# A change to a kernel

A Trainium2 kernel in Tile. Each change is traced through the code before it is run; then its result is given, and at the end why.

## The inputs

From the reference program:

~~~python
D_MODEL = 1024
BATCH = 1
SEQ = 512
DEPTH = 1
DEC_BATCH = 8
DEC_SEQ = 4
PAST_LEN = 4096
PAGE_SIZE = 128
N_META = 16
D_MIX = D_MODEL
D_MLSTM = D_MIX // 2
D_LRU = D_MIX - D_MLSTM
MLSTM_HEADS = 4
MLSTM_HEAD_DIM = D_MLSTM // MLSTM_HEADS
LRU_BLOCKS = 8
LRU_BLOCK_DIM = D_LRU // LRU_BLOCKS
CONV_WIDTH = 4
LRU_C = 8.0
CHUNK = 64
D_FF = ((8 * D_MODEL // 3 + 127) // 128) * 128
EPS = 1e-6
SPLITS = [D_MLSTM, 2 * D_MLSTM, 3 * D_MLSTM, 4 * D_MLSTM, 4 * D_MLSTM + MLSTM_HEADS,
          4 * D_MLSTM + 2 * MLSTM_HEADS, 4 * D_MLSTM + 2 * MLSTM_HEADS + D_LRU]
D_IN = 4 * D_MLSTM + 2 * MLSTM_HEADS + 2 * D_LRU
kernel_name = "hymba_mlstm_rglru_macaron_step"
~~~

## The kernel

This version passes the check below. Parts that the changes do not touch are left out, as marked.

~~~python
from contextlib import ExitStack
import concourse.bass as bass
import concourse.tile as tile
from concourse import mybir
from concourse._compat import with_exitstack
F32 = mybir.dt.float32
F32R = mybir.dt.float32r
AF = mybir.ActivationFunctionType
ALU = mybir.AluOpType
PSUM = bass.MemoryType.PSUM
P = 128
KD = 8
KF = 22
T = 560
C16 = 16
TQ = T - C16
NP = 528
NB = 8
H = 4
EPS = 1e-6
NEG = -1e30
G1, GM, G2, GF = 0, 8, 16, 24
# ... lines 23 to 28 left out
GL = 68
CS = 72
# ... lines 31 to 33 left out
WO = (0, 512, 912, 1184, 1328, 1344)
WTOT = 1376
T0 = (16, 128, 256, 384, 512)
KROWS = (128, 128, 128, 128, 16, 32)
# ... lines 38 to 40 left out
def hymba_step(ctx, tc, xT, wgu1, wdn1, win, wout, wgu2, wdn2, consts, small, c0t, wrg,
# ... lines 42 to 44 left out
    cst = ctx.enter_context(tc.tile_pool(name="cst", bufs=1))
    xsp = ctx.enter_context(tc.tile_pool(name="xsp", bufs=1))
    wp = ctx.enter_context(tc.tile_pool(name="wp", bufs=3))
    tp = ctx.enter_context(tc.tile_pool(name="tp", bufs=5))
    psm = ctx.enter_context(tc.tile_pool(name="psm", bufs=3, space=PSUM))
    psa = ctx.enter_context(tc.tile_pool(name="psa", bufs=2, space=PSUM))
    chunks = []
    def ff_chunks(wgu, wdn):
        for f in range(KF):
            chunks.append((wgu[f, 0], 1024))
            chunks.append((wgu[f, 1], 1024))
        for d in range(KD):
            for c, n in ((0, 1024), (1024, 1024), (2048, 768)):
                chunks.append((wdn[d, :, c:c + n], n))
    ff_chunks(wgu1, wdn1)
    for i in range(25):
        chunks.append((win[i], 1024))
    for d in range(KD):
        chunks.append((wout[d], 1024))
    ff_chunks(wgu2, wdn2)
# ... lines 65 to 93 stand in the diff
    def mm_tile(name="ps"):
        return psm.tile([P, 2, 512], F32, tag="mm", name=name)
    def aux_tile(name="aux"):
        return psa.tile([P, 512], F32, tag="aux", name=name)
    def halves(ap, n):
# ... lines 99 to 110 stand in the diff
    for n in (1024, 512, 128, 1):
        one_m[n] = cst.tile([P, P], F32, name=f"ones{n}")
# ... lines 113 to 134 stand in the diff
        def __init__(self, gcol, c0):
# ... lines 136 to 157 stand in the diff
            ps = mm_tile("psn")
# ... lines 159 to 209 stand in the diff
    act, dve, pool, pe = nc.scalar, nc.vector, nc.gpsimd, nc.tensor
    C, X, sm, om, osm, one_m = e["C"], e["X"], e["sm"], e["om"], e["osm"], e["one_m"]
    nm, n2 = e["nm"], e["n2"]
    mm_tile, aux_tile, halves = e["mm_tile"], e["aux_tile"], e["halves"]
# ... lines 214 to 219 stand in the diff
    pool.memset(ident, 0.0)
    pool.affine_select(out=ident, in_=ident, compare_op=ALU.not_equal, fill=1.0, base=0,
                       pattern=[[-1, P]], channel_multiplier=1)
    cmask = mp.tile([P, P], F32, name="cmask")
    pool.memset(cmask, 0.0)
    pool.affine_select(out=cmask, in_=cmask, compare_op=ALU.is_ge, fill=NEG, base=0,
                       pattern=[[1, P]], channel_multiplier=-1)
    smask = mp.tile([32, NB, 4], F32, name="smask")
    pool.memset(smask, 0.0)
    pool.affine_select(out=smask, in_=smask, compare_op=ALU.is_ge, fill=NEG, base=0,
# ... lines 230 to 245 stand in the diff
    pool.memset(keep[:, NP:].rearrange("p (a b) -> p a b", b=4)[:, :, 0:1], 0.0)
    lam = C[:, LAM:LAM + 4]
    lc = mp.tile([P, 8, 4], F32, name="lc")
    ab, ex, sp, nsp4, sp2, hba, hbx, lt = (lc[:, i, :] for i in range(8))
    act.activation(ab, lam, AF.Abs)
    act.activation(ex, ab, AF.Exp, scale=-1.0)
    log1p_series(dve, mp, ex, lt)
# ... lines 253 to 263 left out
        for hf in range(2):
            nc.scalar.dma_start(wrg[64 * hf:64 * hf + 64, g, :, 64 * hf:64 * hf + 64], e["wrg"][g, hf])
    ps = mm_tile("pgate")
# ... lines 267 to 275 left out
    dve.tensor_scalar(ig, ig, sm[:, 0:1], None, op0=ALU.add)
    act.activation(t2, gf, AF.Identity)
    dve.tensor_scalar(t2, t2, sm[:, 1:2], None, op0=ALU.add)
    act.activation(t1, t2, AF.Abs)
    act.activation(t1, t1, AF.Exp, scale=-1.0)
    act.activation(t1, t1, AF.Ln, bias=1.0)
    dve.scalar_tensor_tensor(lf, t2, 0.0, t1, op0=ALU.min, op1=ALU.subtract)
    def seq(ap, j):
        return ap[:, NP:T].rearrange("p (b j) -> p b j", j=4)[:, :, j]
# ... lines 285 to 291 stand in the diff
    dve.tensor_tensor_scan(mrow, d0, d1, 0.0, op0=ALU.add, op1=ALU.max)
    dve.tensor_tensor_scan(beta, keep, lf, 0.0, op0=ALU.mult, op1=ALU.add)
    A, Bc, E, WS = row("A"), row("Bc"), row("E"), row("WS")
    dve.tensor_tensor(A, beta, mrow, op=ALU.subtract)
    dve.tensor_tensor(Bc, ig, beta, op=ALU.subtract)
    act.activation(E, mrow, AF.Exp, scale=-1.0)
    dve.tensor_scalar(E, E, 1e17, None, op0=ALU.min)
    act.activation(E, E, AF.Square, scale=EPS ** 0.5)
    Wi = mp.tile([H, NB, 4], F32, name="Wi")
# ... lines 301 to 309 stand in the diff
    tot = beta[:, 0:384].rearrange("p (a b) -> p a b", b=P)[:, :, P - 1:P]
    dve.tensor_tensor(blk3(R1[:, :384], 3), blk3(Bc[:, :384], 3), tot.to_broadcast([H, 3, P]), op=ALU.add)
    dve.tensor_tensor(blk3(R23[:, :256], 2), blk3(R1[:, :256], 2),
                      tot[:, 1:3].to_broadcast([H, 2, P]), op=ALU.add)
    dve.tensor_scalar(R23[:, 256:384], R23[:, 0:128], beta[:, 383:384], None, op0=ALU.add)
    al = A[:, NP - 1:NP]
    dve.tensor_scalar(WS[:, 0:128], R23[:, 256:384], al, None, op0=ALU.add)
# ... lines 317 to 354 stand in the diff
        return ps
    def evac(ps, c0, scale=None, name="z"):
        n = (T - c0) // 2
        o = slot(name)
        ov, rv = halves(o[:, :T - c0], n), halves(r[:, c0:], n)
        if scale is None:
            dve.tensor_tensor(ov, ps[:, :, :n], rv, op=ALU.mult)
        else:
            dve.scalar_tensor_tensor(ov, ps[:, :, :n], scale, rv, op0=ALU.mult, op1=ALU.mult)
        return o
    hlru = [None] * 4
    lacc = mp.tile([P, TQ], F32, name="lacc")
# ... lines 367 to 381 stand in the diff
        xc = slot("xc")
        w = lambda j: C[:, CW + 4 * ct + j:CW + 4 * ct + j + 1]
# ... lines 384 to 389 stand in the diff
            for hf in range(2):
                pe.matmul(pz[:, hf, :292], wrg[:, g, ct, :], xc[:, hf * 292:hf * 292 + 292], start=True, stop=True)
            t = slot("th")
            act.activation(halves(t[:, :U], 292), pz[:, :, :292], AF.Tanh, bias=hb[:, ct:ct + 1], scale=0.5)
            th.append(t[:, :U])
        tr, ti = th
        a0, tt = slot("a0")[:, :U], slot("tt")[:, :U]
        act.activation(a0, tr, AF.Exp, bias=nsp4[:, ct:ct + 1], scale=nsp4[:, ct:ct + 1])
        act.activation(tt, tr, AF.Tanh, bias=sp2[:, ct:ct + 1], scale=sp2[:, ct:ct + 1])
# ... lines 399 to 409 left out
        pool.tensor_copy(start(ti), C[:, H0 + 8 * ct:H0 + 8 * ct + 8])
        hs = slot("hs")
        dve.tensor_tensor_scan(hs[:, :U], a0, ti, 0.0, op0=ALU.mult, op1=ALU.add)
        hlru[ct] = hs
        pool.tensor_copy(osm[:, O_HP + ct:O_HP + ct + 1], hs[:, NP - 1:NP])
        pool.tensor_copy(osm[:, O_HS + 8 * ct:O_HS + 8 * ct + 8], smp(hs, 3, 4)[:, :, 0])
        sq = slot("lsq") if ct else lacc
        act.activation(sq[:, :512], hs[:, C16:NP], AF.Square)
# ... lines 418 to 454 stand in the diff
                           cmask.unsqueeze(1).to_broadcast([P, 3, P]), op=ALU.add)
        pool.tensor_copy(Am[:, 496:512], Ab[:, 496:512])
        pool.tensor_tensor(Am[:16, 512:528], Ab[:16, 496:512], cmask[:16, :16], op=ALU.add)
        pool.tensor_tensor(Am[:32, 528:560], Ab[:32, 512:544], smask.rearrange("p b j -> p (b j)"), op=ALU.add)
        W = mp.tile([P, WTOT], F32, tag="W", name="W")
        def wexp(o, n, src, c, rows=P):
# ... lines 461 to 473 stand in the diff
            pe.matmul(dst, ks, qs, start=True, stop=True)
        score(pA[:, 0, :512], 0)
# ... lines 476 to 589 stand in the diff
def log1p_series(dve, mp, x, out):
    s = mp.tile([P, 3, 4], F32, name="l1p")
    z, z2, acc = s[:, 0, :], s[:, 1, :], s[:, 2, :]
    dve.tensor_scalar(z, x, 2.0, None, op0=ALU.add)
# ... lines 594 to 597 left out
    dve.tensor_scalar(acc, z2, 0.0, 2.0 / (2 * n + 1), op0=ALU.mult, op1=ALU.add)
    for k in range(n - 1, -1, -1):
        dve.tensor_tensor(acc, acc, z2, op=ALU.mult)
        dve.tensor_scalar(acc, acc, 2.0 / (2 * k + 1), None, op0=ALU.add)
    dve.tensor_tensor(out, acc, z, op=ALU.mult)
def kernel(**inputs):
# ... lines 604 to 608 left out
    def ff(gate, up, down):
        g, u = (w[0].reshape(KD, P, KF, P).transpose(2, 1, 0, 3).reshape(KF, 1, P, 1024) for w in (gate, up))
        dn = down[0].reshape(KF, P, KD, P).transpose(2, 1, 0, 3).reshape(KD, P, KF * P)
        return f(np.concatenate([g, u], axis=1)), f(dn)
    x = np.concatenate([a["meta_tokens"], a["x_prompt"][0], a["x_sample"].reshape(32, 1024)], axis=0)
    wi = a["w_in"][0]
# ... lines 615 to 625 stand in the diff
        return v.reshape(n, P).T
    consts = np.concatenate([
        vec(a["g_ff1"], 8), vec(a["g_mix"], 8), vec(a["g_ff2"], 8), vec(a["g_final"], 8),
        a["conv_w"][0].reshape(4, 4, P).transpose(2, 1, 0).reshape(P, 16),
        vec(a["conv_b"], 4), vec(a["b_rg_a"], 4), vec(a["b_rg_x"], 4), vec(a["lru_lambda"], 4),
        vec(a["g_mlstm_out"], 4), vec(a["g_lru_out"], 4),
        a["state_conv"][0].reshape(NB, 3, 4, P).transpose(3, 2, 0, 1).reshape(P, 96),
        a["state_lru_h"][0].reshape(NB, 4, P).transpose(2, 1, 0).reshape(P, 32),
        a["state_mlstm_n"][0].transpose(2, 1, 0).reshape(P, 32)], axis=1)
    bg = a["b_gates"][0]
    small = np.concatenate([bg[0:4, None], bg[4:8, None], a["state_mlstm_m"][0].T], axis=1)
    c0t = a["state_mlstm_C"][0].transpose(1, 3, 0, 2)
# ... lines 638 to 640 left out
    arrays = dict(xT=x.T.reshape(KD, P, T), wgu1=wgu1, wdn1=wdn1, win=win, wout=wout, wgu2=wgu2, wdn2=wdn2,
                  consts=consts, small=small, c0t=c0t, wrg=wrg)
# ... lines 643 to 651 left out
    yt = got["y"].reshape(1024, TQ).T
# ... lines 653 to 665 left out
~~~

## The check

Each version is built for the chip and then run in the instruction-level simulator with its race detector on. The run must end, and the outputs must be finite and agree with the reference within bounds. A version can fail by a data race, a semaphore race, a deadlock, NaN or inf, wrong values, a read of memory that it has not written, or a refusal by the build. The simulator fills memory that was never written with NaN and refuses most reads of bytes that still belong to an earlier tile. Tile gives a tile its slot at its first write; tiles of one tag take their slots in the order in which the code first writes them, while other ready work may be reordered; a deadlock over slots is found when the kernel is built. The race detector takes semaphore waits and drains, with what follows from them, as order. Queue order serves between TensorE's matmuls and transposes, except in the row-tile case below; on another engine it does not order a compute instruction's write after an earlier compute instruction's read, whatever the distance. It also counts as data races, when nothing orders them, two engines on one PSUM bank and 32-partition quadrant, reads included; two matmuls from different row tiles of one tiling mode into one bank and quadrant; and two Pool instructions in which different Q7 cores both read or both write the same 16 partitions, the cores being counted from each operand's start partition. A wait on an engine's compute instruction covers its earlier compute instructions. Most reads of SBUF or PSUM bytes last written under another tensor's name are refused, padding included.

## Change 1, to the kernel above

~~~diff
--- before.py
+++ after.py
@@ -65,29 +65,35 @@
     ready = {}
     state = {"emit": 0, "use": 0}
     AHEAD = 2
-    def prep(i):
-        src, n = chunks[i]
+    def w_tiles(i):
         raw = wp.tile([P, 1024], F32, tag="raw", name="raw")
-        nc.sync.dma_start(raw[:, :n], src)
         hi = wp.tile([P, 1024], F32R, tag="hi", name="whi")
         lo = wp.tile([P, 1024], F32R, tag="lo", name="wlo")
-        act.copy(hi[:, :n], raw[:, :n])
-        dve.tensor_tensor(lo[:, :n], raw[:, :n], hi[:, :n], op=ALU.subtract)
         ready[i] = (hi, lo)
+        return raw, hi, lo
+    def w_part(i, t, c, n):
+        raw, hi, lo = t
+        nc.sync.dma_start(raw[:, c:c + n], chunks[i][0][:, c:c + n])
+        act.copy(hi[:, c:c + n], raw[:, c:c + n])
+        dve.tensor_tensor(lo[:, c:c + n], raw[:, c:c + n], hi[:, c:c + n], op=ALU.subtract)
+    def prep_to(i):
+        while state["emit"] <= min(i, len(chunks) - 1):
+            j = state["emit"]
+            w_part(j, w_tiles(j), 0, chunks[j][1])
+            state["emit"] += 1
     def next_w():
         i = state["use"]
         state["use"] += 1
-        while state["emit"] <= min(i + AHEAD, len(chunks) - 1):
-            prep(state["emit"])
-            state["emit"] += 1
+        prep_to(i + AHEAD)
         return ready.pop(i)
-    def split_mm(ps, w, ks, xh, xl, c0, first, last, k0=0):
+    def split_mm(ps, w, ks, xh, xl, c0, first, last, hfs=(0, 1), wk=None):
         wh, wl = w
         n = (T - c0) // 2
         for j, k in enumerate(ks):
-            ws = slice((j + k0) * P, (j + k0 + 1) * P)
+            kk = k if wk is None else wk[j]
+            ws = slice(kk * P, (kk + 1) * P)
             for i, (a, b) in enumerate(((wh, xh), (wh, xl), (wl, xh))):
-                for hf in range(2):
+                for hf in hfs:
                     pe.matmul(ps[:, hf, :n], a[:, ws], b[k][:, c0 + hf * n:c0 + hf * n + n],
                               start=first and j == 0 and i == 0,
                               stop=last and j == len(ks) - 1 and i == 2)
@@ -99,12 +105,7 @@
         return ap.rearrange("p (a b) -> p a b", a=2, b=n)
     X = cst.tile([P, KD, T], F32, name="X")
     C = cst.tile([P, NCONST], F32, name="C")
-    nc.sync.dma_start(X[:, 0, :], xT[0])
-    nc.scalar.dma_start(C, consts)
-    for d in range(1, KD):
-        nc.sync.dma_start(X[:, d, :], xT[d])
     sm = cst.tile([H, 10], F32, name="sm")
-    nc.scalar.dma_start(sm, small)
     eps_c = cst.tile([P, 1], F32, name="eps_c")
     pool.memset(eps_c, EPS)
     one_m = {}
@@ -113,22 +114,18 @@
         pool.memset(one_m[n], 1.0 / n)
     osm = cst.tile([P, NOUT], F32, name="osm")
     om = cst.tile([H, 9], F32, name="om")
+    dum = cst.tile([P, 1], F32, name="dum")
     def new_xs():
         hi = [xsp.tile([P, T], F32R, tag=f"xh{k}", name=f"xh{k}") for k in range(KD)]
         lo = [xsp.tile([P, T], F32R, tag=f"xl{k}", name=f"xl{k}") for k in range(KD)]
         return hi, lo
-    def rsqrt_into(r, ps, n, pool_):
-        w = r.shape[-1]
-        v = pool_(name="rv")[:, :w]
-        act.activation(halves(v, n), ps[:, :, :n], AF.Identity, bias=eps_c)
-        act.activation(r, v, AF.Abs_reciprocal_sqrt)
-        newton(r, v, pool_)
-    def newton(r, v, pool_):
-        w = r.shape[-1]
-        t = pool_(name="rn")[:, :w]
-        dve.scalar_tensor_tensor(t, r, -0.5, v, op0=ALU.mult, op1=ALU.mult)
-        dve.tensor_tensor(t, t, r, op=ALU.mult)
+    def newton(r, v, t, c=0.0):
+        dve.scalar_tensor_tensor(t, v, c, r, op0=ALU.add, op1=ALU.mult)
+        dve.scalar_tensor_tensor(t, t, -0.5, r, op0=ALU.mult, op1=ALU.mult)
         dve.scalar_tensor_tensor(r, t, 1.5, r, op0=ALU.add, op1=ALU.mult)
+    def rsqrt(r, v, t):
+        act.activation(r, v, AF.Abs_reciprocal_sqrt, bias=eps_c)
+        newton(r, v, t, EPS)
     def tmp(name="tmp"):
         return tp.tile([P, T], F32, tag="t", name=name)
     class Norm:
@@ -136,22 +133,26 @@
             self.g, self.c0 = gcol, c0
             self.acc = cst.tile([P, T], F32, tag="acc", name="acc")
             self.r = cst.tile([P, T], F32, tag="r", name="r")
-            if gcol != GF:
-                self.hi, self.lo = new_xs()
-        def add(self, d):
+            self.hi, self.lo = new_xs()
+        def split(self, d):
             c0 = self.c0
             x = X[:, d, c0:]
-            if self.g != GF:
-                g = C[:, self.g + d:self.g + d + 1]
-                act.activation(self.hi[d][:, c0:], x, AF.Identity, scale=g)
-                dve.scalar_tensor_tensor(self.lo[d][:, c0:], x, g, self.hi[d][:, c0:].bitcast(F32),
-                                         op0=ALU.mult, op1=ALU.subtract)
+            g = C[:, self.g + d:self.g + d + 1]
+            act.activation(self.hi[d][:, c0:], x, AF.Identity, scale=g)
+            dve.scalar_tensor_tensor(self.lo[d][:, c0:], x, g, self.hi[d][:, c0:].bitcast(F32),
+                                     op0=ALU.mult, op1=ALU.subtract)
+        def square(self, d):
+            c0 = self.c0
+            x = X[:, d, c0:]
             if d == 0:
                 act.activation(self.acc[:, c0:], x, AF.Square)
             else:
                 s = tmp("sq")
                 act.activation(s[:, c0:], x, AF.Square)
                 pool.tensor_tensor(self.acc[:, c0:], self.acc[:, c0:], s[:, c0:], op=ALU.add)
+        def add(self, d):
+            self.split(d)
+            self.square(d)
         def finish(self):
             c0 = self.c0
             n = (T - c0) // 2
@@ -159,51 +160,144 @@
             for hf in range(2):
                 pe.matmul(ps[:, hf, :n], one_m[1024], self.acc[:, c0 + hf * n:c0 + hf * n + n],
                           start=True, stop=True)
-            rsqrt_into(self.r[:, c0:], ps, n, tmp)
+            t = tmp("rn")
+            rsqrt(halves(self.r[:, c0:], n), ps[:, :, :n], halves(t[:, c0:], n))
             return self.r
-    def ffn(nrm, c0, after):
+    def ffn_up(nrm, c0, hh, hl, f, pg, pu, r):
         n = (T - c0) // 2
-        with tc.tile_pool(name="hp", bufs=1) as hp:
-            hh = [hp.tile([P, T], F32R, name=f"hh{f}") for f in range(KF)]
-            hl = [hp.tile([P, T], F32R, name=f"hl{f}") for f in range(KF)]
-            r = None
-            for f in range(KF):
-                pg, pu = mm_tile("pg"), mm_tile("pu")
-                split_mm(pg, next_w(), range(KD), nrm.hi, nrm.lo, c0, True, True)
-                if r is None:
-                    r = nrm.finish()
-                split_mm(pu, next_w(), range(KD), nrm.hi, nrm.lo, c0, True, True)
-                t, u = tmp("t"), tmp("u")
-                tv, uv, rv = t[:, c0:], u[:, c0:], r[:, c0:]
-                dve.tensor_tensor(halves(tv, n), pg[:, :, :n], halves(rv, n), op=ALU.mult)
-                act.activation(tv, tv, AF.Silu)
-                dve.tensor_tensor(halves(uv, n), pu[:, :, :n], halves(rv, n), op=ALU.mult)
-                dve.tensor_tensor(uv, uv, tv, op=ALU.mult)
-                act.copy(hh[f][:, c0:], uv)
-                dve.tensor_tensor(hl[f][:, c0:], uv, hh[f][:, c0:], op=ALU.subtract)
-            for d in range(KD):
-                ps = mm_tile("pd")
-                for c in range(3):
-                    ks = range(8 * c, min(8 * c + 8, KF))
-                    split_mm(ps, next_w(), ks, hh, hl, c0, c == 0, c == 2)
-                xv = halves(X[:, d, c0:], n)
-                dve.scalar_tensor_tensor(xv, ps[:, :, :n], 0.5, xv, op0=ALU.mult, op1=ALU.add)
-                after.add(d)
+        t, u = tmp("t"), tmp("u")
+        tv, uv, rv = t[:, c0:], u[:, c0:], r[:, c0:]
+        dve.tensor_tensor(halves(tv, n), pg[:, :, :n], halves(rv, n), op=ALU.mult)
+        act.activation(tv, tv, AF.Silu)
+        dve.tensor_tensor(halves(uv, n), pu[:, :, :n], halves(rv, n), op=ALU.mult)
+        dve.tensor_tensor(uv, uv, tv, op=ALU.mult)
+        act.copy(hh[f][:, c0:], uv)
+        dve.tensor_tensor(hl[f][:, c0:], uv, hh[f][:, c0:], op=ALU.subtract)
+    CK = [(0, 8), (8, 16), (16, 22)]
+    def down_mm(ps, w3, hh, hl, c0, hfs=(0, 1), ck=CK):
+        for c, (a, b) in enumerate(ck):
+            w = next_w() if w3 is None else w3[c]
+            split_mm(ps, w, range(a, b), hh, hl, c0, a == 0, b == KF, hfs, range(b - a))
+    def h_tiles(hp):
+        return ([hp.tile([P, T], F32R, name=f"hh{f}") for f in range(KF)],
+                [hp.tile([P, T], F32R, name=f"hl{f}") for f in range(KF)])
+    def resid(ps, d, c0, hfs=(0, 1)):
+        n = (T - c0) // 2
+        xv = halves(X[:, d, c0:], n)[:, hfs[0]:hfs[-1] + 1]
+        dve.scalar_tensor_tensor(xv, ps[:, hfs[0]:hfs[-1] + 1, :n], 0.5, xv, op0=ALU.mult, op1=ALU.add)
     n1 = Norm(G1, 0)
-    for d in range(KD):
-        n1.add(d)
-    nm = Norm(GM, 0)
-    ffn(n1, 0, nm)
+    nc.sync.dma_start(X[:, 0, :], xT[0])
+    nc.scalar.dma_start(C, consts)
+    wt = [w_tiles(i) for i in range(3)]
+    state["emit"] = 3
+    with tc.tile_pool(name="hp1", bufs=1) as hp:
+        hh, hl = h_tiles(hp)
+        p3 = [mm_tile("pg"), mm_tile("pu"), mm_tile("pg")]
+        have_x, have_w, done = -1, [0, 0, 0], [0, 0, 0]
+        for kind, j in (("w", 0), ("x", 0), ("x", 1), ("w", 1), ("x", 2), ("w", 2), ("x", 3), ("w", 0), ("x", 4),
+                        ("w", 1), ("x", 5), ("w", 2), ("x", 6), ("x", 7)):
+            if kind == "w":
+                w_part(j, wt[j], have_w[j] * P, 512)
+                have_w[j] += 4
+            else:
+                if j:
+                    nc.sync.dma_start(X[:, j, :], xT[j])
+                n1.split(j)
+                have_x = j
+            for i in range(3):
+                ks = range(done[i], min(have_x + 1, have_w[i]))
+                if ks:
+                    split_mm(p3[i], ready[i], ks, n1.hi, n1.lo, 0, ks[0] == 0, ks[-1] == KD - 1)
+                    done[i] = ks[-1] + 1
+        nc.scalar.dma_start(sm, small)
+        for i in range(3):
+            next_w()
+        for d in range(KD):
+            n1.square(d)
+        r = None
+        for f in range(KF):
+            pg, pu = (p3[0], p3[1]) if f == 0 else (p3[2] if f == 1 else mm_tile("pg"), mm_tile("pu"))
+            if f > 1:
+                split_mm(pg, next_w(), range(KD), n1.hi, n1.lo, 0, True, True)
+            if f > 0:
+                split_mm(pu, next_w(), range(KD), n1.hi, n1.lo, 0, True, True)
+            else:
+                r = n1.finish()
+            ffn_up(n1, 0, hh, hl, f, pg, pu, r)
+        nm = Norm(GM, 0)
+        for d in range(KD):
+            ps = mm_tile("pd")
+            down_mm(ps, None, hh, hl, 0)
+            resid(ps, d, 0)
+            nm.add(d)
     n2 = Norm(G2, C16)
     mixer(tc, dict(locals()))
-    ffn_after = Norm(GF, C16)
-    ffn(n2, C16, ffn_after)
-    r = ffn_after.finish()
-    for d in range(KD):
-        yt = tmp("yt")
-        dve.scalar_tensor_tensor(yt[:, :TQ], X[:, d, C16:], C[:, GF + d:GF + d + 1], r[:, C16:],
-                                 op0=ALU.mult, op1=ALU.mult)
-        nc.sync.dma_start(y[d], yt[:, :TQ])
+    with tc.tile_pool(name="hp2", bufs=1) as hp:
+        hh, hl = h_tiles(hp)
+        r = None
+        for f in range(KF):
+            pg, pu = mm_tile("pg"), mm_tile("pu")
+            split_mm(pg, next_w(), range(KD), n2.hi, n2.lo, C16, True, True)
+            if r is None:
+                r = n2.finish()
+            split_mm(pu, next_w(), range(KD), n2.hi, n2.lo, C16, True, True)
+            ffn_up(n2, C16, hh, hl, f, pg, pu, r)
+        act.activation(dum, eps_c, AF.Abs_reciprocal_sqrt)
+        acc = cst.tile([P, T], F32, tag="acc", name="acc")
+        rf = cst.tile([P, T], F32, tag="r", name="rf")
+        g = [C[:, GF + d:GF + d + 1] for d in range(KD)]
+        def out_square(d, hf):
+            x, o = X[:, d, C16 + 272 * hf:C16 + 272 * hf + 272], slice(272 * hf, 272 * hf + 272)
+            if d == 0:
+                act.activation(acc[:, o], x, AF.Square)
+            else:
+                s = tmp("sq")
+                act.activation(s[:, :272], x, AF.Square)
+                if d == KD - 1:
+                    act.activation(x, x, AF.Identity, scale=g[d])
+                    return s
+                pool.tensor_tensor(acc[:, o], acc[:, o], s[:, :272], op=ALU.add)
+            act.activation(x, x, AF.Identity, scale=g[d])
+        for d in range(KD - 2):
+            ps = mm_tile("pd")
+            down_mm(ps, None, hh, hl, C16)
+            resid(ps, d, C16)
+            for hf in range(2):
+                out_square(d, hf)
+        nx = len(chunks) - 3
+        prep_to(nx - 1)
+        wh, wl = new_xs()
+        w7, ck7 = [], []
+        for c, (a, b) in enumerate(CK):
+            raw = wp.tile([P, 1024], F32, tag="raw", name="raw")
+            nc.sync.dma_start(raw[:, :(b - a) * P], chunks[nx + c][0])
+            for k in range(a, b, 4):
+                n = min(4, b - k)
+                src = raw[:, (k - a) * P:(k - a + n) * P]
+                hi, lo = wh[len(w7)], wl[len(w7)]
+                act.copy(hi[:, :n * P], src)
+                dve.tensor_tensor(lo[:, :n * P], src, hi[:, :n * P], op=ALU.subtract)
+                w7.append((hi, lo))
+                ck7.append((k, k + n))
+        w67 = ([ready.pop(nx - 3 + i) for i in range(3)], w7)
+        pd = [mm_tile("pd6"), mm_tile("pd7")]
+        for hf in range(2):
+            for j in range(2):
+                down_mm(pd[j], w67[j], hh, hl, C16, (hf,), (CK, ck7)[j])
+                resid(pd[j], KD - 2 + j, C16, (hf,))
+                last = out_square(KD - 2 + j, hf)
+            ps = aux_tile("psf")
+            o = slice(272 * hf, 272 * hf + 272)
+            pe.matmul(ps[:, :272], one_m[1024], acc[:, o], start=True, stop=False)
+            pe.matmul(ps[:, :272], one_m[1024], last[:, :272], start=False, stop=True)
+            rsqrt(rf[:, o], ps[:, :272], tmp("rn")[:, :272])
+            for d in range(KD):
+                x = X[:, d, C16 + 272 * hf:C16 + 272 * hf + 272]
+                eng = pool if d in (2, 5) else dve
+                eng.tensor_tensor(x, x, rf[:, o], op=ALU.mult)
+            for a, b in ((0, 4), (4, 8)):
+                nc.sync.dma_start(y[a:b, :, o].rearrange("d p t -> p d t"),
+                                  X[:, a:b, C16 + 272 * hf:C16 + 272 * hf + 272])
 @with_exitstack
 def mixer(ctx, tc, e):
     nc = tc.nc
@@ -214,6 +308,7 @@
     next_w, split_mm, newton = e["next_w"], e["split_mm"], e["newton"]
     eps_c = e["eps_c"]
     mp = ctx.enter_context(tc.tile_pool(name="mix", bufs=1))
+    dp = ctx.enter_context(tc.tile_pool(name="rows", bufs=1, space=bass.MemoryType.DRAM))
     def slot(name="slot"):
         return mp.tile([P, 592], F32, tag="s", name=name, bufs=24)
     ident = mp.tile([P, P], F32, name="ident")
@@ -230,16 +325,14 @@
                        pattern=[[4, NB], [1, 4]], channel_multiplier=-1)
     pool.affine_select(out=smask, in_=smask, compare_op=ALU.is_ge, fill=NEG, base=0,
                        pattern=[[-4, NB], [0, 4]], channel_multiplier=1)
-    seqm = mp.tile([32, NB], F32, name="seqm")
+    seqm = mp.tile([96, NB], F32, name="seqm")
     pool.memset(seqm, 1.0)
-    pool.affine_select(out=seqm, in_=seqm, compare_op=ALU.is_ge, fill=0.0, base=0,
-                       pattern=[[-4, NB]], channel_multiplier=1)
-    pool.affine_select(out=seqm, in_=seqm, compare_op=ALU.is_ge, fill=0.0, base=3,
-                       pattern=[[4, NB]], channel_multiplier=-1)
-    sel = mp.tile([H, H, P], F32, name="sel")
-    pool.memset(sel, 0.0)
-    pool.affine_select(out=sel, in_=sel, compare_op=ALU.not_equal, fill=1.0, base=0,
-                       pattern=[[-1, H], [0, P]], channel_multiplier=1)
+    for i in range(3):
+        sl = seqm[32 * i:32 * i + 32]
+        pool.affine_select(out=sl, in_=sl, compare_op=ALU.is_ge, fill=0.0, base=0,
+                           pattern=[[-4, NB]], channel_multiplier=1)
+        pool.affine_select(out=sl, in_=sl, compare_op=ALU.is_ge, fill=0.0, base=3,
+                           pattern=[[4, NB]], channel_multiplier=-1)
     keep = mp.tile([H, T], F32, name="keep")
     pool.memset(keep, 1.0)
     pool.memset(keep[:, 0:512].rearrange("p (a b) -> p a b", b=128)[:, :, 0:1], 0.0)
@@ -285,7 +378,7 @@
     m0 = sm[:, 2:10]
     d0, d1, mrow, beta = row("d0"), row("d1"), row("mrow"), row("beta")
     dve.tensor_copy(d0, lf)
-    pool.memset(seq(d0, 0), NEG)
+    dve.memset(seq(d0, 0), NEG)
     dve.tensor_copy(d1, ig)
     dve.tensor_tensor(seq(d1, 0), seq(lf, 0), m0, op=ALU.add)
     dve.tensor_tensor(seq(d1, 0), seq(d1, 0), seq(ig, 0), op=ALU.max)
@@ -301,9 +394,13 @@
     dve.tensor_tensor(Wi, A[:, NP:T].rearrange("p (b j) -> p b j", j=4),
                       m0.unsqueeze(2).to_broadcast([H, NB, 4]), op=ALU.add)
     act.activation(Wi, Wi, AF.Exp)
+    rows = dp.tile([3, H, TQ], F32, name="rows")
+    nc.sync.dma_start(rows[0], A[:, C16:])
+    nc.sync.dma_start(rows[1], E[:, C16:])
+    nc.sync.dma_start(rows[2, :, :32], Wi.rearrange("p b j -> p (b j)"))
     dve.tensor_copy(om[:, 0:1], mrow[:, NP - 1:NP])
     dve.tensor_copy(om[:, 1:9], seq(mrow, 3))
-    nc.scalar.dma_start(e["o_m"], om)
+    nc.sync.dma_start(e["o_m"], om)
     def blk3(ap, n):
         return ap.rearrange("p (a b) -> p a b", a=n, b=P)
     R1, R23 = row("R1"), row("R23")
@@ -317,38 +414,44 @@
     dve.tensor_scalar(WS[:, 128:256], R23[:, 128:256], al, None, op0=ALU.add)
     dve.tensor_scalar(WS[:, 256:384], R1[:, 256:384], al, None, op0=ALU.add)
     dve.tensor_scalar(WS[:, 384:NP], Bc[:, 384:NP], al, None, op0=ALU.add)
-    dve.tensor_tensor(WS[:, NP:T].rearrange("p (b j) -> p b j", j=4),
+    ws3 = mp.tile([H, 3, 32], F32, name="ws3")
+    dve.tensor_tensor(ws3[:, 0, :].rearrange("p (b j) -> p b j", j=4),
                       Bc[:, NP:T].rearrange("p (b j) -> p b j", j=4),
                       seq(A, 3).unsqueeze(2).to_broadcast([H, NB, 4]), op=ALU.add)
+    dve.tensor_copy(ws3[:, 1:3, :], ws3[:, 0:1, :].to_broadcast([H, 2, 32]))
     PAIR = {(0, 1): 4, (0, 2): 5, (0, 3): 6, (1, 2): 7, (1, 3): 8, (2, 3): 9}
     col = mp.tile([P, 18, H], F32, name="col")
-    pc = aux_tile("pcol")
-    def to_col(i, src):
-        n = src.shape[-1]
-        pe.matmul(pc[:n, i * H:i * H + H], src, ident[:H, :H], start=True, stop=True)
-    for b in range(4):
-        to_col(b, Bc[:, b * P:b * P + P])
-        to_col(10 + b, WS[:, b * P:b * P + P])
-    to_col(4, R1[:, 0:128])
-    to_col(7, R1[:, 128:256])
-    to_col(9, R1[:, 256:384])
-    to_col(5, R23[:, 0:128])
-    to_col(8, R23[:, 128:256])
-    to_col(6, R23[:, 256:384])
-    to_col(14, Bc[:, 512:NP])
-    to_col(15, WS[:, 512:NP])
-    to_col(16, Bc[:, NP:T])
-    to_col(17, WS[:, NP:T])
-    flat = col.rearrange("p a h -> p (a h)")
-    dve.tensor_copy(flat[:, 0:14 * H], pc[:, 0:14 * H])
-    dve.tensor_copy(flat[:16, 14 * H:16 * H], pc[:16, 14 * H:16 * H])
-    dve.tensor_copy(flat[:32, 16 * H:18 * H], pc[:32, 16 * H:18 * H])
-    act.activation(flat[:, 10 * H:14 * H], flat[:, 10 * H:14 * H], AF.Exp)
-    act.activation(flat[:16, 15 * H:16 * H], flat[:16, 15 * H:16 * H], AF.Exp)
-    act.activation(flat[:32, 17 * H:18 * H], flat[:32, 17 * H:18 * H], AF.Exp)
-    wm = mp.tile([32, H, NB], F32, name="wm")
-    for h in range(H):
-        dve.tensor_scalar(wm[:, h, :], seqm, col[:32, 17, h:h + 1], None, op0=ALU.mult)
+    wm = mp.tile([96, H, NB], F32R, name="wm")
+    def columns():
+        pc = aux_tile("pcol")
+        def to_col(i, src):
+            n = src.shape[-1]
+            pe.matmul(pc[:n, i * H:i * H + H], src, ident[:H, :H], start=True, stop=True)
+        for b in range(4):
+            to_col(b, Bc[:, b * P:b * P + P])
+            to_col(10 + b, WS[:, b * P:b * P + P])
+        to_col(4, R1[:, 0:128])
+        to_col(7, R1[:, 128:256])
+        to_col(9, R1[:, 256:384])
+        to_col(5, R23[:, 0:128])
+        to_col(8, R23[:, 128:256])
+        to_col(6, R23[:, 256:384])
+        to_col(14, Bc[:, 512:NP])
+        to_col(15, WS[:, 512:NP])
+        to_col(16, Bc[:, NP:T])
+        to_col(17, ws3.rearrange("p a b -> p (a b)"))
+        flat = col.rearrange("p a h -> p (a h)")
+        dve.tensor_copy(flat[:, 0:10 * H], pc[:, 0:10 * H])
+        dve.tensor_copy(flat[:16, 14 * H:15 * H], pc[:16, 14 * H:15 * H])
+        dve.tensor_copy(flat[:32, 16 * H:17 * H], pc[:32, 16 * H:17 * H])
+        act.activation(flat[:, 10 * H:14 * H], pc[:, 10 * H:14 * H], AF.Exp)
+        act.activation(flat[:16, 15 * H:16 * H], pc[:16, 15 * H:16 * H], AF.Exp)
+        act.activation(flat[:96, 17 * H:18 * H], pc[:96, 17 * H:18 * H], AF.Exp)
+        wsp = mp.tile([96, H], F32R, name="wsp")
+        dve.tensor_copy(wsp, col[:96, 17, :])
+        dve.tensor_tensor(wsp[64:96, :], col[64:96, 17, :], wsp[64:96, :].bitcast(F32), op=ALU.subtract)
+        dve.tensor_tensor(wm, wsp.bitcast(F32).unsqueeze(2).to_broadcast([96, H, NB]),
+                          seqm.unsqueeze(1).to_broadcast([96, H, NB]), op=ALU.mult)
     def proj(c0):
         ps = mm_tile("pz")
         split_mm(ps, next_w(), range(KD), nm.hi, nm.lo, c0, True, True)
@@ -367,15 +470,16 @@
     U = 584
     def smp(ap, j0, j1):
         return ap[:, 531:587].rearrange("p (b j) -> p b j", j=7)[:, :, j0:j1]
-    def lru(ct, ps):
+    def lru(ct):
+        ps = proj(0)
         xp = slot("xp")
         pool.memset(xp[:, 0:3], 0.0)
+        pool.tensor_copy(smp(xp, 0, 3),
+                         C[:, CS + 24 * ct:CS + 24 * ct + 24].rearrange("p (b j) -> p b j", j=3))
         dve.tensor_tensor(xp[:, 3:283], ps[:, 0, :280], r[:, :280], op=ALU.mult)
         dve.tensor_tensor(xp[:, 283:531], ps[:, 1, :248], r[:, 280:NP], op=ALU.mult)
         dve.tensor_tensor(smp(xp, 3, 7), ps[:, 1, 248:280].rearrange("p (b j) -> p b j", j=4),
                           r[:, NP:T].rearrange("p (b j) -> p b j", j=4), op=ALU.mult)
-        pool.tensor_copy(smp(xp, 0, 3),
-                         C[:, CS + 24 * ct:CS + 24 * ct + 24].rearrange("p (b j) -> p b j", j=3))
         pool.tensor_copy(osm[:, O_CP + 3 * ct:O_CP + 3 * ct + 3], xp[:, 528:531])
         pool.tensor_copy(osm[:, O_CS + 24 * ct:O_CS + 24 * ct + 24].rearrange("p (b j) -> p b j", j=3),
                          smp(xp, 4, 7))
@@ -384,6 +488,8 @@
         dve.tensor_scalar(xc[:, :U], xp[:, 0:U], w(0), C[:, CB + ct:CB + ct + 1], op0=ALU.mult, op1=ALU.add)
         for j in range(1, 4):
             dve.scalar_tensor_tensor(xc[:, :U], xp[:, j:j + U], w(j), xc[:, :U], op0=ALU.mult, op1=ALU.add)
+        yield
+        yield
         th = []
         for g, hb in ((0, hba), (1, hbx)):
             pz = mm_tile("prg")
@@ -418,37 +524,22 @@
         act.activation(sq[:, 512:TQ].rearrange("p (b j) -> p b j", j=4), smp(hs, 0, 4), AF.Square)
         if ct:
             pool.tensor_tensor(lacc, lacc, sq[:, :TQ], op=ALU.add)
-    for ct in range(4):
-        lru(ct, proj(0))
-    def bcast(dst_n, src, name):
-        ps = mm_tile(name)
-        n = dst_n // 2
-        return ps, n
     hn = [None] * H
-    def head_load(h):
-        d = {}
-        d["c0"] = mp.tile([P, NB, P], F32, tag="c0", name="c0", bufs=2)
-        nc.scalar.dma_start(d["c0"], e["c0t"][h])
-        d["k"] = evac(proj(0), 0, 128 ** -0.5, "kT")
-        d["q"] = evac(proj(C16), C16, None, "qT")
-        d["v"] = evac(proj(0), 0, None, "vT")
-        return d
-    def head(h, d):
-        kT, qT, vT, c0 = d["k"], d["q"], d["v"], d["c0"]
-        pa = mm_tile("pa")
-        for hf in range(2):
-            pe.matmul(pa[:, hf, :272], sel[:, h, :], A[:, C16 + hf * 272:C16 + hf * 272 + 272], start=True, stop=True)
-        Ab = slot("Ab")
-        act.copy(halves(Ab[:, :TQ], 272), pa[:, :, :272])
-        pe_ = mm_tile("pe")
-        for hf in range(2):
-            pe.matmul(pe_[:, hf, :272], sel[:, h, :], E[:, C16 + hf * 272:C16 + hf * 272 + 272], start=True, stop=True)
-        Eb = slot("Eb")
-        act.copy(halves(Eb[:, :TQ], 272), pe_[:, :, :272])
-        pw = aux_tile("pw")
-        pe.matmul(pw[:, :32], sel[:, h, :], Wi.rearrange("p b j -> p (b j)"), start=True, stop=True)
+    def head(h):
+        c0 = mp.tile([P, NB, P], F32, tag="c0", name="c0", bufs=2)
+        nc.scalar.dma_start(c0, e["c0t"][h])
+        Ab, Eb = slot("Ab"), slot("Eb")
         Wb = mp.tile([P, NB, 4], F32, tag="Wb", name="Wb", bufs=2)
-        act.copy(Wb.rearrange("p b j -> p (b j)"), pw[:, :32])
+        nc.sync.dma_start(Ab[:, :TQ], rows[0, h].partition_broadcast(P))
+        nc.sync.dma_start(Eb[:, :TQ], rows[1, h].partition_broadcast(P))
+        nc.sync.dma_start(Wb.rearrange("p b j -> p (b j)"), rows[2, h, :32].partition_broadcast(P))
+        kT = evac(proj(0), 0, 128 ** -0.5, "kT")
+        yield
+        qT = evac(proj(C16), C16, None, "qT")
+        yield
+        vT = evac(proj(0), 0, None, "vT")
+        if h == 0:
+            columns()
         Am = slot("Am")
         pool.tensor_tensor(Am[:, 0:112], Ab[:, 0:112], cmask[:, 16:128], op=ALU.add)
         pool.tensor_tensor(blk3(Am[:, 112:496], 3), blk3(Ab[:, 112:496], 3),
@@ -461,13 +552,16 @@
             act.activation(W[:rows, o:o + n], src[:rows], AF.Exp, bias=col[:rows, c, h:h + 1])
         for i in range(4):
             for j in range(i, 4):
-                a = T0[j] if j > i or i else C16
                 a = max(C16, 128 * j)
                 b = 128 * (j + 1) if j < 3 else NP
                 wexp(WO[i] + a - T0[i], b - a, (Am if i == j else Ab)[:, a - C16:b - C16], i if i == j else PAIR[i, j])
         wexp(WO[4], 16, Am[:, 512:528], 14, 16)
         wexp(WO[5], 32, Am[:, 528:560], 16, 32)
-        pA, pB = mm_tile("pA"), mm_tile("pB")
+        kv3 = mp.tile([P, 2, 3, 32], F32, tag="kv3", name="kv3", bufs=2)
+        pool.tensor_copy(kv3[:, 0], kT[:, NP:T].unsqueeze(1).to_broadcast([P, 3, 32]))
+        pool.tensor_copy(kv3[:, 1], vT[:, NP:T].unsqueeze(1).to_broadcast([P, 3, 32]))
+        yield
+        pA, pB = mm_tile("pA"), aux_tile("pB")
         def score(dst, i):
             ks = kT[:, 128 * i:128 * i + KROWS[i]] if i < 4 else kT[:, 512:NP] if i == 4 else kT[:, NP:T]
             qs = qT[:, T0[i] - C16:512] if i < 5 else qT[:, 512:TQ]
@@ -476,114 +570,174 @@
         score(pA[:, 1, :400], 1)
         score(pA[:16, 1, 400:416], 4)
         score(pA[:32, 1, 416:448], 5)
-        score(pB[:, 0, 0:272], 2)
-        score(pB[:, 0, 272:416], 3)
-        for rows, src, o, n in ((P, pA[:, 0, :512], 0, 512), (P, pA[:, 1, :400], 512, 400),
-                                (P, pB[:, 0, :416], 912, 416), (16, pA[:16, 1, 400:416], 1328, 16),
-                                (32, pA[:32, 1, 416:448], 1344, 32)):
-            dve.tensor_tensor(W[:rows, o:o + n], src, W[:rows, o:o + n], op=ALU.mult)
-        K = mp.tile([P, 6, P], F32, tag="K", name="K", bufs=2)
-        V = mp.tile([P, 6, 132], F32, tag="V", name="V", bufs=2)
+        score(pB[:, 0:272], 2)
+        score(pB[:, 272:416], 3)
+        for rws, src, o, n in ((P, pA[:, 0, :512], 0, 512), (P, pA[:, 1, :400], 512, 400),
+                               (P, pB[:, :416], 912, 416), (16, pA[:16, 1, 400:416], 1328, 16),
+                               (32, pA[:32, 1, 416:448], 1344, 32)):
+            dve.tensor_tensor(W[:rws, o:o + n], src, W[:rws, o:o + n], op=ALU.mult)
+        D = slot("D")
+        pool.tensor_tensor(D[:, 112:512], W[:, 112:512], W[:, 512:912], op=ALU.add)
+        pool.tensor_tensor(D[:, 240:512], D[:, 240:512], W[:, 912:1184], op=ALU.add)
+        pool.tensor_tensor(D[:, 368:512], D[:, 368:512], W[:, 1184:1328], op=ALU.add)
+        pool.tensor_tensor(D[:16, 496:512], D[:16, 496:512], W[:16, 1328:1344], op=ALU.add)
+        K = mp.tile([P, 5, P], F32, tag="K", name="K", bufs=1)
+        V = mp.tile([P, 5, 132], F32, tag="V", name="V", bufs=2)
+        V5 = mp.tile([32, P], F32, tag="V5", name="V5", bufs=2)
+        K5s = mp.tile([96, P], F32R, tag="K5s", name="K5s", bufs=2)
+        V5s = mp.tile([96, P], F32R, tag="V5s", name="V5s", bufs=2)
+        v5w = mp.tile([96, P], F32, tag="v5w", name="v5w", bufs=1)
         pool.memset(V[:, :, 128:129], 1.0)
-        for src, dst in ((vT, V), (kT, K)):
-            pt = mm_tile("pt")
+        for src, dst, j in ((vT, V, 1), (kT, K, 0)):
+            pt, pt2 = aux_tile("pt"), aux_tile("pt2")
             for i in range(4):
-                pe.transpose(pt[:, 0, 128 * i:128 * i + 128], src[:, 128 * i:128 * i + 128], ident)
-            pe.transpose(pt[:16, 1, 0:128], src[:, 512:NP], ident)
-            pe.transpose(pt[:32, 1, 128:256], src[:, NP:T], ident)
-            act.copy(dst[:, 0:4, :P], blk3(pt[:, 0, :], 4))
-            act.copy(dst[:16, 4, :P], pt[:16, 1, 0:128])
-            act.copy(dst[:32, 5, :P], pt[:32, 1, 128:256])
+                pe.transpose(pt[:, 128 * i:128 * i + 128], src[:, 128 * i:128 * i + 128], ident)
+            pe.transpose(pt2[:16, 0:128], src[:, 512:NP], ident)
+            pe.transpose(pt2[:96, 128:256], kv3[:, j].rearrange("p a b -> p (a b)"), ident)
+            act.copy(dst[:, 0:4, :P], blk3(pt, 4))
+            act.copy(dst[:16, 4, :P], pt2[:16, 0:128])
+            if j:
+                act.copy(V5, pt2[:32, 128:256])
+                act.activation(v5w, pt2[:96, 128:256], AF.Identity, scale=col[:96, 17, h:h + 1])
+                act.copy(V5s, v5w)
+                dve.tensor_tensor(V5s[64:96], v5w[64:96], V5s[64:96].bitcast(F32), op=ALU.subtract)
+            else:
+                act.copy(K5s, pt2[:96, 128:256])
+                dve.tensor_tensor(K5s[32:64], pt2[32:64, 128:256], K5s[32:64].bitcast(F32), op=ALU.subtract)
+        Vm = mp.tile([96, NB, P], F32R, tag="Vm", name="Vm")
+        dve.tensor_tensor(Vm, V5s.bitcast(F32).unsqueeze(1).to_broadcast([96, NB, P]),
+                          seqm.unsqueeze(2).to_broadcast([96, NB, P]), op=ALU.mult)
+        yield
         qw = mp.tile([P, NB, 4], F32, tag="qw", name="qw", bufs=2)
         qn = mp.tile([P, NB, 4], F32, tag="qn", name="qn", bufs=2)
         pool.tensor_tensor(qw, qT[:, 512:TQ].rearrange("p (b j) -> p b j", j=4), Wb, op=ALU.mult)
         n0 = C[:, N0 + 8 * h:N0 + 8 * h + 8]
         pool.tensor_tensor(qn, qw, n0.unsqueeze(2).to_broadcast([P, NB, 4]), op=ALU.mult)
-        pn, pd = mm_tile("pn"), mm_tile("pd")
-        for ps, lhs in ((pn, lambda i: V[:KROWS[i], i, :P]), (pd, lambda i: one_m[1][:KROWS[i], :])):
-            for i in range(5):
-                a = T0[i] - C16
-                pe.matmul(ps[:, 0, a:512], lhs(i), W[:KROWS[i], WO[i]:WO[i] + 512 - a], start=i == 0, stop=i == 4)
-            pe.matmul(ps[:, 1, 0:32], lhs(5), W[:32, WO[5]:WO[5] + 32], start=True, stop=False)
+        pn, pd = mm_tile("pn"), aux_tile("pden")
+        for i in range(5):
+            a = T0[i] - C16
+            pe.matmul(pn[:, 0, a:512], V[:KROWS[i], i, :P], W[:KROWS[i], WO[i]:WO[i] + 512 - a],
+                      start=i == 0, stop=i == 4)
+        pe.matmul(pn[:, 1, 0:32], V5, W[:32, WO[5]:WO[5] + 32], start=True, stop=False)
         for b in range(NB):
             pe.matmul(pn[:, 1, 4 * b:4 * b + 4], c0[:, b, :], qw[:, b, :], start=False, stop=b == NB - 1)
-        pe.matmul(pd[:, 1, 0:32], one_m[1], qn.rearrange("p b j -> p (b j)"), start=False, stop=True)
+        pe.matmul(pd[:, 0:112], one_m[1], W[:, 0:112], start=True, stop=True)
+        pe.matmul(pd[:, 112:512], one_m[1], D[:, 112:512], start=True, stop=True)
+        pe.matmul(pn[:, 1, 64:96], one_m[1][:32, :], W[:32, WO[5]:WO[5] + 32], start=True, stop=False)
+        pe.matmul(pn[:, 1, 64:96], one_m[1], qn.rearrange("p b j -> p (b j)"), start=False, stop=True)
         sq, dd, rs = slot("sq"), slot("dd"), slot("rs")
         act.activation(sq[:, :512], pn[:, 0, :], AF.Square)
         act.activation(sq[:, 512:TQ], pn[:, 1, :32], AF.Square)
-        pv = mm_tile("pv")
-        for hf in range(2):
-            pe.matmul(pv[:, hf, :272], one_m[128], sq[:, hf * 272:hf * 272 + 272], start=True, stop=True)
-        act.activation(dd[:, :512], pd[:, 0, :], AF.Square, scale=EPS ** 0.5)
-        act.activation(dd[:, 512:TQ], pd[:, 1, :32], AF.Square, scale=EPS ** 0.5)
+        act.activation(dd[:, :512], pd, AF.Square, scale=EPS ** 0.5)
+        act.activation(dd[:, 512:TQ], pn[:, 1, 64:96], AF.Square, scale=EPS ** 0.5)
         dve.tensor_tensor(dd[:, :TQ], dd[:, :TQ], Eb[:, :TQ], op=ALU.max)
-        dve.tensor_tensor(halves(dd[:, :TQ], 272), pv[:, :, :272], halves(dd[:, :TQ], 272), op=ALU.add)
+        dve.tensor_tensor(K[:, 0:4, :], K[:, 0:4, :], col[:, 10:14, h:h + 1].to_broadcast([P, 4, P]), op=ALU.mult)
+        dve.tensor_scalar(K[:16, 4, :], K[:16, 4, :], col[:16, 15, h:h + 1], None, op0=ALU.mult)
+        yield
+        pv = aux_tile("pv")
+        pe.matmul(pv, one_m[128], sq[:, 0:512], start=True, stop=True)
+        pe.matmul(pn[:, 1, 128:160], one_m[128], sq[:, 512:TQ], start=True, stop=True)
+        dve.tensor_tensor(dd[:, :512], pv, dd[:, :512], op=ALU.add)
+        dve.tensor_tensor(dd[:, 512:TQ], pn[:, 1, 128:160], dd[:, 512:TQ], op=ALU.add)
         act.activation(rs[:, :TQ], dd[:, :TQ], AF.Abs_reciprocal_sqrt)
-        newton(rs[:, :TQ], dd[:, :TQ], slot)
+        newton(rs[:, :TQ], dd[:, :TQ], slot("nt")[:, :TQ])
         g = gh2[:, h:h + 1]
         o = slot("hn")
         dve.scalar_tensor_tensor(o[:, :512], pn[:, 0, :], g, rs[:, :512], op0=ALU.mult, op1=ALU.mult)
         dve.scalar_tensor_tensor(o[:, 512:TQ], pn[:, 1, :32], g, rs[:, 512:TQ], op0=ALU.mult, op1=ALU.mult)
         hn[h] = o
-        Vm = mp.tile([32, NB, P], F32, tag="Vm", name="Vm")
-        for b in range(NB):
-            act.activation(Vm[:, b, :], V[:32, 5, :P], AF.Identity, scale=wm[:, h, b:b + 1])
+        yield
         px = mm_tile("px")
         for hf in range(2):
-            pe.matmul(px[:, hf, :], K[:32, 5, :], Vm[:, 4 * hf:4 * hf + 4, :].rearrange("p b e -> p (b e)"),
+            pe.matmul(px[:, hf, :], K5s, Vm[:, 4 * hf:4 * hf + 4, :].rearrange("p b e -> p (b e)"),
                       start=True, stop=True)
         pool.tensor_tensor(c0, c0, Wb[:, :, 3:4].to_broadcast([P, NB, P]), op=ALU.mult)
         cf = c0.rearrange("p (a b) e -> p a (b e)", a=2)
         dve.tensor_tensor(cf, cf, px, op=ALU.add)
         nc.sync.dma_start(e["o_cs"][h], c0)
         py = aux_tile("py")
-        pe.matmul(py[:, 256:264], K[:32, 5, :], wm[:, h, :], start=True, stop=True)
+        pe.matmul(py[:, 256:264], K5s, wm[:, h, :], start=True, stop=True)
         ns = osm[:, O_NS + 8 * h:O_NS + 8 * h + 8]
         dve.tensor_tensor(ns, n0, Wb[:, :, 3], op=ALU.mult)
         dve.tensor_tensor(ns, ns, py[:, 256:264], op=ALU.add)
-        dve.tensor_tensor(K[:, 0:4, :], K[:, 0:4, :], col[:, 10:14, h:h + 1].to_broadcast([P, 4, P]), op=ALU.mult)
-        dve.tensor_scalar(K[:16, 4, :], K[:16, 4, :], col[:16, 15, h:h + 1], None, op0=ALU.mult)
         for i in range(5):
             pe.matmul(py[:, 0:129], K[:KROWS[i], i, :], V[:KROWS[i], i, 0:129], start=i == 0, stop=i == 4)
         cp = mp.tile([P, P], F32, tag="cp", name="cp", bufs=2)
         act.copy(cp, py[:, :P])
         dve.tensor_copy(osm[:, O_NP + h:O_NP + h + 1], py[:, P:P + 1])
-        nc.scalar.dma_start(e["o_cp"][h], cp)
-    prev = head_load(0)
-    for h in range(H):
-        nxt = head_load(h + 1) if h + 1 < H else None
-        head(h, prev)
-        prev = nxt
-    nc.scalar.dma_start(e["o_small"], osm)
+        nc.sync.dma_start(e["o_cp"][h], cp)
+    yg = [None] * 4
+    def gate_lru(ct):
+        o = evac(proj(C16), C16, None, "yg")
+        act.activation(o[:, :TQ], o[:, :TQ], AF.Gelu_apprx_tanh)
+        yg[ct] = o
+        yield
     mix = [None] * 8
-    for h in range(H):
+    def norm_lru():
+        pl, px = aux_tile("pl"), aux_tile("pl2")
+        pe.matmul(pl, one_m[512], lacc[:, :512], start=True, stop=True)
+        pe.matmul(px[:, :32], one_m[512], lacc[:, 512:TQ], start=True, stop=True)
+        rl, t = slot("rl"), slot("rlt")
+        act.activation(rl[:, :512], pl, AF.Abs_reciprocal_sqrt, bias=eps_c)
+        act.activation(rl[:, 512:TQ], px[:, :32], AF.Abs_reciprocal_sqrt, bias=eps_c)
+        newton(rl[:, :512], pl, t[:, :512], EPS)
+        newton(rl[:, 512:TQ], px[:, :32], t[:, 512:TQ], EPS)
+        for ct in range(4):
+            hs = hlru[ct]
+            g = C[:, GL + ct:GL + ct + 1]
+            lh = slot("lh")
+            dve.scalar_tensor_tensor(lh[:, :512], hs[:, C16:NP], g, rl[:, :512], op0=ALU.mult, op1=ALU.mult)
+            dve.scalar_tensor_tensor(lh[:, 512:TQ].rearrange("p (b j) -> p b j", j=4), smp(hs, 0, 4), g,
+                                     rl[:, 512:TQ].rearrange("p (b j) -> p b j", j=4), op0=ALU.mult, op1=ALU.mult)
+            o = yg[ct]
+            dve.tensor_tensor(o[:, :TQ], o[:, :TQ], lh[:, :TQ], op=ALU.mult)
+            mix[4 + ct] = o
+    def gate_head(h):
         o = evac(proj(C16), C16, None, "o")
         act.activation(o[:, :TQ], o[:, :TQ], AF.Tanh, scale=0.5)
         dve.scalar_tensor_tensor(o[:, :TQ], o[:, :TQ], 1.0, hn[h][:, :TQ], op0=ALU.add, op1=ALU.mult)
         mix[h] = o
-    pl = mm_tile("pl")
-    for hf in range(2):
-        pe.matmul(pl[:, hf, :272], one_m[512], lacc[:, hf * 272:hf * 272 + 272], start=True, stop=True)
-    rl = slot("rl")[:, :TQ]
-    e["rsqrt_into"](rl, pl, 272, slot)
+        yield
+    later = []
+    def step(task=None, n=1):
+        for i in range(n):
+            if task is not None:
+                later.append(task)
+                next(task, None)
+            for t in list(later):
+                if t is not task and next(t, later) is later:
+                    later.remove(t)
+    for h in range(H):
+        t = head(h)
+        next(t)
+        for old in list(later):
+            if next(old, later) is later:
+                later.remove(old)
+        for i in range(2):
+            next(t)
+            for old in list(later):
+                if next(old, later) is later:
+                    later.remove(old)
+        later.append(t)
+        step(lru(h))
     for ct in range(4):
-        hs = hlru[ct]
-        g = C[:, GL + ct:GL + ct + 1]
-        lh = slot("lh")
-        dve.scalar_tensor_tensor(lh[:, :512], hs[:, C16:NP], g, rl[:, :512], op0=ALU.mult, op1=ALU.mult)
-        dve.scalar_tensor_tensor(lh[:, 512:TQ].rearrange("p (b j) -> p b j", j=4), smp(hs, 0, 4), g,
-                                 rl[:, 512:TQ].rearrange("p (b j) -> p b j", j=4), op0=ALU.mult, op1=ALU.mult)
-        o = evac(proj(C16), C16, None, "yg")
-        act.activation(o[:, :TQ], o[:, :TQ], AF.Gelu_apprx_tanh)
-        dve.tensor_tensor(o[:, :TQ], o[:, :TQ], lh[:, :TQ], op=ALU.mult)
-        mix[4 + ct] = o
+        step(gate_lru(ct))
+    while later:
+        step()
+    nc.sync.dma_start(e["o_small"], osm)
+    for h in range(H):
+        step(gate_head(h))
+        if h == 0:
+            norm_lru()
+    step()
     mh, ml = e["new_xs"]()
-    for k in range(8):
+    order = [4, 5, 6, 7, 0, 1, 2, 3]
+    for k in order:
         act.copy(mh[k][:, C16:], mix[k][:, :TQ])
         dve.tensor_tensor(ml[k][:, C16:], mix[k][:, :TQ], mh[k][:, C16:], op=ALU.subtract)
     for d in range(KD):
         ps = mm_tile("po")
-        split_mm(ps, next_w(), range(8), mh, ml, C16, True, True)
+        split_mm(ps, next_w(), order, mh, ml, C16, True, True)
         xv = halves(X[:, d, C16:], 272)
         dve.tensor_tensor(xv, ps[:, :, :272], xv, op=ALU.add)
         n2.add(d)
@@ -615,11 +769,11 @@
     gates = np.zeros((1024, P), wi.dtype)
     gates[:, 0:4] = wi[:, 2048:2052]
     gates[:, 32:36] = wi[:, 2052:2056]
-    tiles = [gates] + [wi[:, 2056 + P * c:2056 + P * c + P] for c in range(4)]
+    tiles = [gates]
     for h in range(4):
-        tiles += [wi[:, o + P * h:o + P * h + P] for o in (512, 0, 1024)]
+        tiles += [wi[:, o + P * h:o + P * h + P] for o in (512, 0, 1024, 2056)]
+    tiles += [wi[:, 2568 + P * c:2568 + P * c + P] for c in range(4)]
     tiles += [wi[:, 1536 + P * h:1536 + P * h + P] for h in range(4)]
-    tiles += [wi[:, 2568 + P * c:2568 + P * c + P] for c in range(4)]
     win = np.stack(tiles).reshape(25, KD, P, P).transpose(0, 2, 1, 3).reshape(25, P, 1024)
     wout = a["w_out"][0].reshape(KD, P, KD, P).transpose(2, 1, 0, 3).reshape(KD, P, 1024)
     def vec(v, n):
~~~

### Trace

1. Inventory in diff order.
- Weight prep is split into `w_tiles`, `w_part`, `prep_to` (tags raw/hi/lo, 3 slots each). `split_mm` gains `hfs` and `wk`.
- The X, C and `sm` loads move. `dum` is added.
- `rsqrt_into` becomes `rsqrt`, and `newton` takes `t` and `c`.
- `Norm` always takes xs tiles and is divided into `split` and `square`. `finish` changes after its first PSUM tile.
- `ffn` becomes `ffn_up`, `down_mm` and `resid`, with a hand-scheduled opening on three "mm" tiles `p3` and a hand-scheduled ending on `w67`, `pd` and `psf`.
- Mixer: DRAM pool `rows`, `seqm` on 96 partitions, `sel` removed, `ws3`, `columns()`, and `wm` as F32R.
- `lru` and `head` become generators. `pB`, `pt`, `pt2`, `pden` and `pv` use aux banks, and `kv3`, `D`, `V5`, `K5s`, `V5s` and `v5w` are new.
- Gates and the LRU norm are reordered, as is the `win` tile order on the host.

2. Weight opening. `wt = [w_tiles(i) for i in range(3)]` sets `ready[0..2]`, and `emit` becomes 3. The schedule gives each j two `w_part` calls of 512 columns: `have_w[j] * P` is 0, then 512. Trips: ("w",0) loads k 0-3 of chunk 0. ("x",0) sets have_x=0, so i=0 gets `range(0, 1)`. ("x",1) gives i=0 `range(1, 2)`. ("w",1) gives i=1 `range(0, 2)`. After ("x",2), ("w",2) gives i=2 `range(0, 3)`. At ("x",7) each i has have_w 8, so the last k is 7 and `ks[-1] == KD - 1` closes the group. Does `start` fire twice? It needs `ks[0] == 0`, j==0 and, inside `split_mm`, i==0, so only once per half. Each half is its own bank, so the interleaved groups do not clear each other's bits.

3. Chunk numbering: chunk 0 is gate 0, chunk 1 is up 0, chunk 2 is gate 1. `p3` holds pg0, pu0, pg1, which agrees. Three `next_w()` calls take use to 3 and prefetch through chunk 4. At f=1 only `pu` is computed, with chunk 3. The sequence holds.

4. PSUM supply in the opening. `psm` has bufs=3 with tag "mm", each tile `[P, 2, 512]` F32, which is two banks. `psa` has two one-bank tiles. That is 6 + 2 = 8 banks, so all of PSUM is taken. The opening loop writes `p3[0]`, `p3[1]` and `p3[2]` in that order, filling all three mm slots. Which reads release them? `p3[0]` and `p3[1]` are read in `ffn_up` at f=0; `p3[2]` is read in `ffn_up` at f=1.

5. What runs between those writes and the reads? At f=0 the branch is `else: r = n1.finish()`. `finish` opens with `ps = mm_tile("psn")`. This line sits between two hunks (old line 158), so it is unchanged. It asks for a fourth tile of tag "mm". Its first write is `pe.matmul(ps[:, hf, :n], one_m[1024], ...)`, which needs a slot.

6. Can any of the three slots be freed first? The reader of `p3[0]` is `dve.tensor_tensor(halves(tv, n), pg[:, :, :n], halves(rv, n), op=ALU.mult)`, with `rv = r[:, c0:]`. The reader of `p3[1]` is the same form on `pu`, with `rv` again. `p3[2]` is read at f=1 with the same `r`. `r` is written only by `rsqrt(halves(self.r[:, c0:], n), ps[:, :, :n], ...)`, whose input is the psn tile. So psn waits for a release, every release waits for `r`, and `r` waits for psn. Could psn take a slot before `p3[2]`? Tiles of one tag are first written in code order, and the first write of `p3[2]` comes at the ("w",2) trip, well before `finish`. Reordering cannot open the ring.

7. Contrast with the old body: `pg` was written, then `finish` took psn, and `pu` came after. That is three mm tiles, with psn releasable without `pg` being read. The second half at f=0 in `mixer`'s follow-up keeps that order: `split_mm(pg...)`, `n2.finish()`, `split_mm(pu...)`. Only the opening holds three tiles across `finish`. The finding is a slot cycle.

8. Would a build refusal while the code is traced come before this? Operands: `newton(rl[:, :512], pl, ...)` and `rsqrt(..., ps, ...)` give the Vector engine one PSUM input each; the Trainium skill's PSUM page allows at most one, so these are legal. `K5s[32:64]` with `pt2[32:64]`, and `V5s[64:96]` with `v5w[64:96]`, start in matching quadrants. The GpSimd additions (`D`, `kv3`) touch SBUF only. DMAs of A, E and Wi go from SBUF to DRAM rows, never PSUM.

9. Mixer space: K goes from 6144 to 2560 bytes, V from 6336 to 4224, and `sel` frees 2048. `V5`, `K5s`, `V5s`, `v5w`, `kv3` and `ws3` add about 5.5 KiB. The net is a decrease, so no space refusal arises here.

10. Mixer order. The host `tiles` are the gates, then per h (512, 0, 1024, 2056), which is k, q, v, lru. `head(h)` is advanced three times, covering k, q and v, then `step(lru(h))` takes the fourth. Then come four 2568 tiles for `gate_lru` and four 1536 tiles for `gate_head`. These match. In bank 1 of `pn`, the group at 0:32 closes before `start=True` at 64:96, and the group at 128:160 follows. A start clears bits and not data, so the finished sums stay.

11. Ending. After d=5, use is nx-3 and chunks through nx-2 are prepared; `prep_to(nx - 1)` adds one, so three hi/lo pairs fit three slots. `w7` has pieces 4,4,4,4,4,2, so six of the eight xs tiles are used. `acc` at d=7 is held back in `last` and added by the second matmul into `psf`. The values look coherent.

12. Weighing. The only fault found is the ring of steps 5 and 6. It depends on no timing: three live mm tiles all need `r`, and `r` needs a fourth. The slot allocator should run out while the kernel is built, before any data moves. The forecast is a deadlock over PSUM slots at `n1.finish()`.

Verdict before the run: it deadlocks (chance of passing: 3 in 100).

### Result

The version deadlocked.

~~~text
DeadlockException: Deadlock detected!
Tile psn_388 (needed by I-389, InstMatmult from kernel.py::161) is waiting for a slot of tag 'mm' of pool 'psm' (bufs=3); all of that tag's slots are held by pg_165, pg_167, pu_166.
Tile whi_470 (needed by I-473, InstTensorCopy from kernel.py::77) is waiting for a slot of tag 'hi' of pool 'wp' (bufs=3); all of that tag's slots are held by whi_355, whi_361, whi_406.
Tile raw_641 (needed by I-644, InstDMACopy from kernel.py::76) is waiting for a slot of tag 'raw' (without tag= or offset=, a tile's tag is its name) of pool 'wp' (bufs=3); all of that tag's slots are held by raw_469, raw_523, raw_587.
If the tiles on a line above must be live at the same time, raise bufs= for their tag or give some of them another tag.
  line 802, in kernel: with tile.TileContext(nc) as tc:
~~~

## Trying a fix

Steps 5 and 6 found this fault: `psn_388` waits for tag 'mm' of pool 'psm' (bufs=3) while `pg_165`, `pu_166` and `pg_167` hold it. The `whi_470` and `raw_641` lines follow from that stall. `finish` needs PSUM outside 'mm', and `psa` is idle there.

~~~diff
--- before.py
+++ after.py
@@ -157,10 +157,10 @@
             c0 = self.c0
             n = (T - c0) // 2
-            ps = mm_tile("psn")
+            t = tmp("rn")
             for hf in range(2):
-                pe.matmul(ps[:, hf, :n], one_m[1024], self.acc[:, c0 + hf * n:c0 + hf * n + n],
-                          start=True, stop=True)
-            t = tmp("rn")
-            rsqrt(halves(self.r[:, c0:], n), ps[:, :, :n], halves(t[:, c0:], n))
+                ps = aux_tile("psn")
+                o = slice(c0 + hf * n, c0 + hf * n + n)
+                pe.matmul(ps[:, :n], one_m[1024], self.acc[:, o], start=True, stop=True)
+                rsqrt(self.r[:, o], ps[:, :n], t[:, o])
             return self.r
     def ffn_up(nrm, c0, hh, hl, f, pg, pu, r):
~~~

Each half of 280 or 272 columns fits one 512-column aux tile, and its release needs only `rsqrt`, not `pg` or `pu`. So `r` can be written while all three mm tiles stay held. PSUM stays at 6 + 2 = 8 banks, and every call of `finish` uses aux tiles briefly. The main risk is a second fault in the mixer or the ending, such as a race between Pool instructions on `seqm`, that the build refusal hid. Chance of passing: 76 in 100.

The patched version passed the check.

The run confirms that the slot cycle is gone and that no second fault stops the check in the simulator; the patched version was not run on a chip. The patch cures the fault and keeps all three opening accumulators ahead of `finish`. It gives up one pass over both halves in `rsqrt`: each half now has its own. The `finish` calls of `n1` and `n2`, before and after the mixer, share the patched lines.

## Why change 1 failed

The deciding rule comes from the check's statement on slots and first-write order, with `bufs=3` in the code: a tile can get its first write only when its tag has a free slot, and a slot comes free only after its tile's last use. A tile that feeds the value needed by every holder's readers therefore cannot be the fourth of that tag. Before the change the first writes ran pg, psn, pu, so only one accumulator was held when psn was written.

On a chip. The build stops while the instructions are being ordered, so no program exists and nothing reaches a chip.

The trace in hindsight. The forecast was right, and by the reported cause. Steps 4 to 6 decided it.

Step 9 is false in "V from 6336 to 4224": 5 × 132 × 4 bytes × 2 buffers is 5280. The listed additions come to 5504 bytes, so the net is still a decrease and its conclusion stands.

Steps 2, 3, 10 and 11 bear on lines that the patched version leaves alone. Its pass bears out in the simulator what they conclude about chunk order, PSUM groups and the ending. Step 11 is false in one detail: `acc` is not held back. `last` holds the square of the d=7 block, while `acc` holds the sum over the seven earlier blocks and feeds the first matmul into `psf`. The total is the same.

To carry over. When a change writes more tiles of one tag before a value that their readers need is ready, count the tiles of that tag that only those readers can release, then check whether computing the value needs more slots of the same tag than `bufs` leaves.
